# A change to a kernel

A Trainium2 kernel in raw Bass. Each change is traced through the code before it is run; then its result is given, and at the end why.

## The inputs

From the reference program:

~~~python
D_MODEL = 1024
BATCH = 1
SEQ = 256
DEPTH = 2
CHUNK = 64
EPS = 1e-6
SGU_BLOCK = 128
SGU_GROUPS = 8
SGU_WIDTH = D_MODEL // 2
SGU_GDIM = SGU_WIDTH // SGU_GROUPS
GDN_HEADS = 4
GDN_DK = 128
GDN_DV = 128
GDN_CONV = 4
GDN_QK = GDN_HEADS * GDN_DK
GDN_V = GDN_HEADS * GDN_DV
CONV_CH = 2 * GDN_QK + GDN_V
IN_EVEN = 2 * SGU_WIDTH + CONV_CH + GDN_V + 2 * GDN_HEADS
SPLITS_EVEN = (SGU_WIDTH, 2 * SGU_WIDTH, 2 * SGU_WIDTH + CONV_CH,
               2 * SGU_WIDTH + CONV_CH + GDN_V, 2 * SGU_WIDTH + CONV_CH + GDN_V + GDN_HEADS)
MIX_EVEN = SGU_WIDTH + GDN_V
SB_HEADS = 16
SB_DIM = D_MODEL // SB_HEADS
SB_BLOCK = 128
D_FF = 2816
N_EXPERTS = 8
TOP_K = 2
N_EVEN = (DEPTH + 1) // 2
N_ODD = DEPTH // 2
kernel_name = 'hybrid_sgu_gdn_stickbreak_moe_trunk'
~~~

The reference program's inputs, by name, type and shape:

~~~text
x: float32 [1, 256, 1024]
e_norm1: float32 [1, 1024]
e_w_in: float32 [1, 1024, 3080]
e_sgu_ln_g: float32 [1, 512]
e_sgu_ln_b: float32 [1, 512]
e_sgu_w: float32 [1, 8, 128, 128]
e_sgu_b: float32 [1, 8, 128]
e_conv_w: float32 [1, 4, 1536]
e_a_log: float32 [1, 4]
e_dt_bias: float32 [1, 4]
e_o_norm: float32 [1, 128]
e_w_out: float32 [1, 1024, 1024]
e_norm2: float32 [1, 1024]
e_ffn_w1: float32 [1, 1024, 2816]
e_ffn_w3: float32 [1, 1024, 2816]
e_ffn_w2: float32 [1, 2816, 1024]
o_norm1: float32 [1, 1024]
o_w_qkv: float32 [1, 1024, 3072]
o_w_out: float32 [1, 1024, 1024]
o_norm2: float32 [1, 1024]
o_router: float32 [1, 1024, 8]
o_moe_w1: float32 [1, 8, 1024, 2816]
o_moe_w3: float32 [1, 8, 1024, 2816]
o_moe_w2: float32 [1, 8, 2816, 1024]
final_norm: float32 [1024]
~~~

## The kernel

This version passes the check below. Parts that the changes do not touch are left out, as marked.

~~~python
import math
from collections import namedtuple
from contextlib import ExitStack
import concourse.bass as bass
from concourse import mybir
F32 = mybir.dt.float32
F32R = mybir.dt.float32r
I32 = mybir.dt.int32
ALU = mybir.AluOpType
ACT = mybir.ActivationFunctionType
# ... lines 11 to 17 stand in the diff
          o_w_out, o_norm2, o_router, o_moe_w1, o_moe_w3, o_moe_w2, final_norm, out):
    SEQ, D = x.shape[1], x.shape[2]
    TILES, DC = SEQ // P, D // P
# ... lines 21 to 23 left out
    H = e_a_log.shape[1]
# ... lines 25 to 27 left out
    CH = 64
    NCH = SEQ // CH
    U = H * TILES
    SB_H, SB_D = 16, 64
    FF = e_ffn_w1.shape[2]
    FC = FF // P
    NE = o_router.shape[2]
    CW = 256
    SLOTS, SMALL = P, 64
# ... lines 37 to 42 left out
    R_EVEN, RING, SPLITS = 5, 11, 3
    N_IN, N_OUT, N_QKV = 12, D // CW, 3 * D // CW
    N_QK = 2 * D // CW
    FG = FF // CW
# ... lines 47 to 49 left out
    A_WO = A_QKV + N_QKV
    A_MOE = A_WO + N_OUT
    assert PER % RING == 0 and PER % SPLITS == 0 and FG == 11
    HC = DC // 2
# ... lines 54 to 57 left out
    ITEM = {at_up(g, half): ("up", g, half) for g in range(FG) for half in range(2)}
# ... lines 59 to 72 left out
    HALF, HB = FF // 2, FC // 2
    UP_COLS = ((0, 512), (512, 512), (1024, HALF - 1024))
    def big(q):
        return q % 2 == 0
    PHASE = [(q, a) for q in range(NE) for a in range(2 if big(q) else 1)]
    PHASES = len(PHASE)
    LAST = [max(n for n in range(PHASES) if PHASE[n][0] == q) for q in range(NE)]
    WORK = [("up", 0), ("up", 1)]
# ... lines 81 to 101 stand in the diff
                n_raw += 1
# ... lines 103 to 133 stand in the diff
    ARRIVE_ON = [RING + k for k in range(ARRIVE - RING)] + sorted(range(RING), key=lambda s: dense_last[s])
    def arrive_sem(v):
        return ARRIVE_ON[v % ARRIVE]
    def arrive_base(k):
        return 0 if k >= RING else 32 * sum(slot_of(m) == k for m in range(A_MOE))
# ... lines 139 to 154 stand in the diff
            return e_w_in[0], w_in_cols[i]
        if i < A_FFN:
# ... lines 157 to 160 left out
    with ExitStack() as ctx:
        def sb(name, shape, dt=F32, stack=ctx):
            return stack.enter_context(nc.sbuf_tensor(name, shape, dt))
        def sem(name):
            return ctx.enter_context(nc.semaphore(name))
        PIECE = DC * CW
# ... lines 167 to 170 left out
        x_hi = sb("x_hi", [P, DC, SEQ], F32R)
        x_lo = sb("x_lo", [P, DC, SEQ], F32R)
# ... lines 173 to 183 stand in the diff
        level = sb("level", [P, LEVELS, P])
        iota = sb("iota", [P, P])
# ... lines 186 to 188 left out
        ba = sb("ba", [P, TILES, 2 * H])
# ... lines 190 to 197 stand in the diff
        mv = sb("mv", [P, TILES, 2])
# ... lines 199 to 229 left out
        def in_ring(lo, n):
            if lo < ARENAS[0][1]:
                return arena_a[:, lo:lo + n]
            return arena_c[:, lo - ARENAS[1][0]:lo - ARENAS[1][0] + n]
# ... lines 234 to 252 left out
        def over(start):
            at = [start]
            def put(name, shape, dt=F32):
                t = nc.alloc_sbuf_tensor_at(name, shape, dt, offset=at[0])
                at[0] += -(-4 * math.prod(shape[1:]) // 32) * 32
                return t
            return put, at
        put, end = over(level_at)
        sel_p = put("sel_p", [P, TILES, SLOTS])
        sel_w = put("sel_w", [P, TILES, SLOTS])
        back = put("back", [SLOTS, TILES, P])
        assert end[0] <= level_at + 4 * LEVELS * P
        y_exp = over(gain_at + 4 * D)[0]("y_exp", [SLOTS, D])
        put, end = over(x_at)
        xg_hi = put("xg_hi", [P, DC, SLOTS], F32R)
        xg_lo = put("xg_lo", [P, DC, SLOTS], F32R)
        u_act = put("u_act", [P, HALF])
        xg_raw = put("xg_raw", [P, DC, SMALL])
        assert end[0] <= gain_at
        put, end = over(odd_at)
        m_hi = [put(f"m_hi{k}", [P, HB, P], F32R) for k in range(2)]
        m_lo = [put(f"m_lo{k}", [P, HB, P], F32R) for k in range(2)]
        assert end[0] <= nc.sbuf_usable_end
        m_raw = [over(odd_at + 4 * HALF * k)[0](f"m_raw{k}", [P, HB, P]) for k in range(2)]
# ... lines 277 to 288 stand in the diff
        R7 = NE - 1
        rank4 = y_exp[:, 0:4 * R7 * R7].rearrange("p (k a b) -> p k a b", k=4, a=R7)
# ... lines 291 to 298 left out
        ps = ctx.enter_context(nc.psum_tensor("ps", [P, 8, 512], F32))
# ... lines 300 to 305 left out
        ring_in = [sem(f"ring_in{i}") for i in range(ARRIVE)]
        hi_done, lo_done, piece_used = sem("hi_done"), sem("lo_done"), sem("piece_used")
# ... lines 308 to 335 left out
        silu_done, act_ready, hT_done, hTh_ready, hTl_ready = (
            sem(n) for n in ("silu_done", "act_ready", "hT_done", "hTh_ready", "hTl_ready"))
# ... lines 338 to 344 left out
        prep_col, prep_done, gather_done, back_done, xgh_ready, xgl_ready, back_ready = (
            sem(n) for n in ("prep_col", "prep_done", "gather_done", "back_done", "xgh_ready", "xgl_ready", "back_ready"))
        y_act, y_vec, scat_done, scat_added = sem("y_act"), sem("y_vec"), sem("scat_done"), sem("scat_added")
        raw_used, gated_done, order_ready = sem("raw_used"), sem("gated_done"), sem("order_ready")
        out_ready, out_sem = sem("out_ready"), sem("out_sem")
        block = ctx.enter_context(nc.Block())
        PARTS = len(UP_COLS)
        ACT0, TURN0 = TILES * FG, FG
# ... lines 353 to 362 left out
        def turn_blocks(b):
# ... lines 364 to 370 stand in the diff
                p = STEPS[v - 1]
                if LAST[p.q] == p.n:
                    return p.q
            return None
        def used(eng, i, n=None):
            eng.wait_ge(piece_used, i + 1 if n is None else n * PER + (i + 1))
        def count(n, per, c):
            return c if n is None else n * per + c
        def product(pe, o, a_hi, a_lo, b_hi, b_lo, first, last):
            pe.matmul(o, a_hi, b_hi, start=first, stop=False)
            pe.matmul(o, a_hi, b_lo, start=False, stop=False)
            return pe.matmul(o, a_lo, b_hi, start=False, stop=last)
        @block.sync
        def _(sp):
# ... lines 385 to 408 left out
            for i in range(A_MOE):
# ... lines 410 to 414 left out
                if A_FFN <= i < A_QKV:
                    for m, w, rows, cs in item_sources(i - A_FFN, e_ffn_w1, e_ffn_w3, e_ffn_w2):
                        src = w[0, rows, cs]
                        if ITEM[i - A_FFN][0] == "up":
                            src = src.rearrange("(c p) n -> p c n", p=P)
# ... lines 420 to 426 stand in the diff
                    waited[0] = units
# ... lines 428 to 451 stand in the diff
                    for m, w, rows, cs in item_sources(p, o_moe_w1, o_moe_w3, o_moe_w2):
                        src = w[0][bass.ds(e, 1), rows, cs]
                        if ITEM[p][0] == "up":
                            src = src.rearrange("e (c p) n -> p (e c) n", p=P)
# ... lines 456 to 554 left out
        def _(act):
# ... lines 556 to 576 left out
            def split_hi(i, n=None):
                if n is None:
# ... lines 579 to 581 left out
                    slot = slots[i]
                else:
                    slot, turn = (i - A_ITEM) % RING, (i - A_ITEM) // RING
# ... lines 585 to 595 stand in the diff
            split_hi(1)
            act.wait_ge(ld_ba, 16)
            act.activation(ba_hi[:, :, :], w_ba[:, :, :], ACT.Copy).then_inc(bah_ready, 1)
# ... lines 599 to 776 left out
            head_hi(SB_H // 2 - 1)
# ... lines 778 to 787 stand in the diff
            def gathered(q):
                for b in range(2):
# ... lines 790 to 800 stand in the diff
                    act.wait_ge(hT_done, TURN0 + PARTS * n)
                for b, (c0, w) in enumerate(UP_COLS):
                    act.activation(u_act[:, c0:c0 + w], ps[:, b, 0:w], ACT.Silu).then_inc(silu_done, 1)
            def turned_hi(n, parts=range(PARTS)):
                for b in parts:
# ... lines 806 to 842 stand in the diff
                act.activation(y_exp[:, 512:D], ps[0:SLOTS, 1, :], ACT.Copy).then_inc(y_act, 1)
            def evac_xg(k):
                for b in range(2):
                    act.wait_ge(gather_done, k * 2 + (2 * NE + b + 1))
                    act.activation(x_hi[:, 4 * b:4 * b + 4, 0:SLOTS], ps[:, 6 + b, :].rearrange("p (c n) -> p c n", c=4),
                                   ACT.Copy).then_inc(xgh_ready, 1)
# ... lines 849 to 854 stand in the diff
                    evac_xg(it)
                    ffn(1, A_ITEM, ACT1, TURN1, 0, it, ALL_PARTS, {PER - 1: lambda: evac_y(it)})
# ... lines 857 to 859 left out
        def _(pe):
# ... lines 861 to 1221 left out
            def turn_up(n, parts=range(PARTS)):
                pe.wait_ge(act_ready, ACT0 + PARTS * (n + 1))
                for b in parts:
                    if n == 0 and b == 2:
                        pe.wait_ge(hTl_ready, TURN0 + 1)
# ... lines 1227 to 1314 stand in the diff
                    pe.wait_ge(hTl_ready, TURN0 + PARTS * (n + 1))
                    if st.q and (n == 0 or PHASE[n - 1][0] != st.q):
                        pe.wait_ge(y_act, st.q)
# ... lines 1318 to 1343 stand in the diff
                pe.wait_ge(prep_done, k * 2 + 2 * (NE + 1))
                pe.wait_ge(xgl_ready, k * 2 + 2 * NE)
# ... lines 1346 to 1379 left out
        def _(vec):
# ... lines 1381 to 1390 left out
            def norm(k, last=False, between=None):
# ... lines 1392 to 1398 left out
                if not last:
                    for b in range(4):
                        vec.wait_ge(xh_ready, 4 * k + b + 1)
                        cs = slice(2 * b, 2 * b + 2)
                        tt(x_lo[:, cs, :], ps[:, b, :].rearrange("p (c n) -> p c n", c=2), x_hi[:, cs, :].bitcast(F32),
                           ALU.subtract).then_inc(xl_ready, 1)
            def split_lo(i, n=None):
                vec.wait_ge(hi_done, count(n, PER, i + 1))
# ... lines 1407 to 1416 stand in the diff
                for k in range(KCONV - 1):
# ... lines 1418 to 1651 left out
            head_out(SB_H // 2 - 1)
# ... lines 1653 to 1660 stand in the diff
            vec.tensor_copy(logits_T, ps[0:NE, 6, 0:SEQ]).then_inc(lgT_ready, 1)
# ... lines 1662 to 1690 left out
            def places(q, source=nat):
                n = SLOTS if big(q) else SMALL
                for t in range(TILES):
                    ts(sel_p[:, t, 0:n], iota[:, 0:n], source[:, t, q:q + 1], source[:, 2 + t, q:q + 1], ALU.is_equal,
                       ALU.mult).then_inc(prep_done, 1)
            def places_gated(q, source=nat):
                n = SLOTS if big(q) else SMALL
                slot = iota[:, 0:n].unsqueeze(1).to_broadcast([P, SLOTS // n, n])
                for t in range(TILES):
                    ts(sel_w[:, t, :].rearrange("p (a n) -> p a n", n=n), slot, source[:, t, q:q + 1], source[:, 4 + t, q:q + 1],
                       ALU.is_equal, ALU.mult).then_inc(gated_done, 1)
# ... lines 1702 to 1709 left out
            for t in range(TILES):
# ... lines 1711 to 1719 stand in the diff
                e_of = iota[:, 0:R7].unsqueeze(2).to_broadcast([P, R7, R7])
                tt(rank4[:, 0], theirs, own_c, ALU.is_gt)
                tt(rank4[:, 1], theirs, own_c, ALU.is_equal)
# ... lines 1723 to 1733 stand in the diff
                after(vec.tensor_copy(tab[:, :, 0:1], nat[:, :, 0:1]))
                vec.tensor_copy(order_i[0:1, :], tab[0:1, 6, 0:NE]).then_inc(order_ready, 1)
            def list_items():
# ... lines 1737 to 1753 left out
            def gathered(q):
                for b in range(2):
                    vec.wait_ge(xgh_ready, 2 * q + b + 1)
                    src = ps[:, gather_bank(q, b), :]
                    if big(q):
# ... lines 1759 to 1766 stand in the diff
                    tt(u_act[:, c0:c0 + w], u_act[:, c0:c0 + w], ps[:, 3 + b, 0:w], ALU.mult).then_inc(act_ready, 1)
            def turned_lo(n, parts=range(PARTS)):
                for b in parts:
                    vec.wait_ge(hTh_ready, TURN0 + PARTS * n + b + 1)
                    blocks = turn_blocks(b)
# ... lines 1772 to 1837 stand in the diff
                vec.tensor_copy(col6[:, :, :, :], table[:, :, :, bass.ds(k, 1)]).then_inc(prep_col, 1)
                vec.wait_ge(prep_col, it + 1)
# ... lines 1840 to 1881 left out
def kernel(**inputs):
# ... lines 1883 to 1888 left out
    for name in _INS:
        a = _np.ascontiguousarray(inputs[name])
        arrays[f"in_{name}_dram"] = a
        args.append(nc.dram_tensor(f"in_{name}_dram", a.shape, _mybir.dt.from_np(a.dtype), kind="ExternalInput").ap())
    for i, (shape, dtype) in enumerate(_OUTS):
        dt = _mybir.dt.from_np(_np.dtype(dtype))
        args.append(nc.dram_tensor(f"out_{i}_dram", shape, dt, kind="ExternalOutput").ap())
# ... lines 1896 to 1899 left out
~~~

## The check

Each version is built for the chip and then run in the instruction-level simulator with its race detector on. The run must end, and the outputs must be finite and agree with the reference within bounds. A version can fail by a data race, a semaphore race, a deadlock, NaN or inf, wrong values, a read of memory that it has not written, or a refusal by the build. The simulator fills memory that was never written with NaN and refuses most reads of bytes that still belong to an earlier tile. The race detector takes semaphore waits and drains, with what follows from them, as order. Queue order serves between TensorE's matmuls and transposes, except in the row-tile case below; on another engine it does not order a compute instruction's write after an earlier compute instruction's read, whatever the distance. It also counts as data races, when nothing orders them, two engines on one PSUM bank and 32-partition quadrant, reads included; two matmuls from different row tiles of one tiling mode into one bank and quadrant; and two Pool instructions in which different Q7 cores both read or both write the same 16 partitions, the cores being counted from each operand's start partition. A wait on an engine's compute instruction covers its earlier compute instructions. Most reads of SBUF or PSUM bytes last written under another tensor's name are refused, padding included.

## Change 1, to the kernel above

~~~diff
--- before.py
+++ after.py
@@ -11,7 +11,8 @@
 AX = mybir.AxisListType
 P = 128
 EPS = 1e-6
-Step = namedtuple("Step", "kind n q a j hook part size big at ends")
+Step = namedtuple("Step", "kind n q a j part size big at ends pieces")
+Piece = namedtuple("Piece", "kind q a part size big last")
 EXP_LN = "natural_log_exp_and_others"
 def trunk(nc, x, e_norm1, e_w_in, e_sgu_ln_g, e_sgu_ln_b, e_sgu_w, e_sgu_b, e_conv_w, e_a_log,
           e_dt_bias, e_o_norm, e_w_out, e_norm2, e_ffn_w1, e_ffn_w3, e_ffn_w2, o_norm1, o_w_qkv,
@@ -81,21 +82,30 @@
     for n in range(2, PHASES):
         WORK += [("down", n - 2), ("up", n)]
     WORK += [("down", PHASES - 2), ("down", PHASES - 1)]
-    STEPS, n_big, n_raw = [], 0, 0
+    STEPS, PIECES, n_big, n_raw = [], [], 0, 0
+    def new_piece(*what):
+        PIECES.append(Piece(*what, None))
+        return len(PIECES) - 1
     for kind, n in WORK:
         q, a = PHASE[n]
+        todo = []
         if kind == "up":
-            todo = [Step(kind, n, q, a, j, None, (j // 2, j % 2), HALF if big(q) else FF, big(q), 0, False) for j in range(2 * DC)]
+            for j in range(2 * DC):
+                part, halves = (j // 2, j % 2), (a,) if big(q) else (0, 1)
+                on = [(new_piece(kind, q, half, part, HALF, big(q)), 0) for half in halves]
+                todo.append(Step(kind, n, q, a, j, part, HALF, big(q), 0, False, on))
         else:
-            todo = []
-            for half in ((a,) if big(q) else (0, 1)):
-                for j in range(0, HB, 2):
-                    at = len(todo)
-                    hook = at if big(q) else at // 2 if at % 2 == 0 else None
-                    todo.append(Step(kind, n, q, half, at, hook, (j, min(2, HB - j)), min(2, HB - j) * D, big(q), 0, False))
+            for half in (a,) if big(q) else (0, 1):
+                for j in range(HB):
+                    if j % 2 == 0:
+                        v = new_piece(kind, q, half, (j, min(2, HB - j)), min(2, HB - j) * D, big(q))
+                    todo.append(Step(kind, n, q, half, len(todo), j, D, big(q), 0, False, [(v, (j % 2) * D)]))
         todo[-1] = todo[-1]._replace(ends=True)
         for st in todo:
-            STEPS.append(st._replace(at=n_big if big(q) else n_raw))
+            at = n_big if big(q) else n_raw
+            STEPS.append(st._replace(at=at))
+            for v, _ in st.pieces:
+                PIECES[v] = PIECES[v]._replace(last=at)
             if big(q):
                 n_big += 1
             else:
@@ -103,31 +113,33 @@
     A_ITEM = A_MOE + n_big
     ARENAS = ((0, R_EVEN * DC * CW), (R_EVEN * DC * CW, RING * DC * CW))
     ARRIVE = 18
+    def claim(taken, lo, hi, mark):
+        over = [x for x in taken if x[0] < hi and lo < x[1]]
+        left = [x for x in taken if not (x[0] < hi and lo < x[1])]
+        for x in over:
+            if x[0] < lo:
+                left.append((x[0], lo, x[2]))
+            if hi < x[1]:
+                left.append((hi, x[1], x[2]))
+        taken[:] = left + [(lo, hi, mark)]
+        return [x[2] for x in over]
     def place_pieces():
         dense_end = {}
         for i in range(A_MOE):
             dense_end[slot_of(i)] = i
-        taken = [(slot * DC * CW, (slot + 1) * DC * CW, "unit", i) for slot, i in dense_end.items()]
+        taken = [(slot * DC * CW, (slot + 1) * DC * CW, (True, i)) for slot, i in dense_end.items()]
         at = slot_of(A_MOE) * DC * CW
         arena = 0 if at < ARENAS[0][1] else 1
         where = []
-        for st in STEPS:
-            if at + st.size > ARENAS[arena][1]:
+        for pc in PIECES:
+            if at + pc.size > ARENAS[arena][1]:
                 arena = 1 - arena
                 at = ARENAS[arena][0]
-            lo, hi = at, at + st.size
-            over = [x for x in taken if x[0] < hi and lo < x[1]]
-            taken = [x for x in taken if not (x[0] < hi and lo < x[1])]
-            for x in over:
-                if x[0] < lo:
-                    taken.append((x[0], lo, x[2], x[3]))
-                if hi < x[1]:
-                    taken.append((hi, x[1], x[2], x[3]))
-            units = max([x[3] + 1 for x in over if x[2] == "unit"], default=0)
-            raws = max([x[3] + 1 for x in over if x[2] == "raw"], default=0)
-            taken.append((lo, hi, "unit", A_MOE + st.at) if st.big else (lo, hi, "raw", st.at))
-            where.append((lo, units, raws))
-            at = hi
+            old = claim(taken, at, at + pc.size, (pc.big, (A_MOE if pc.big else 0) + pc.last))
+            units = max([i + 1 for unit, i in old if unit], default=0)
+            raws = max([i + 1 for unit, i in old if not unit], default=0)
+            where.append((at, units, raws))
+            at += pc.size
         return where
     WHERE = place_pieces()
     dense_last = {s: max(i for i in range(A_MOE) if slot_of(i) == s) for s in range(RING)}
@@ -139,16 +151,32 @@
     def arrive_count(v):
         return arrive_base(arrive_sem(v)) + 16 * (v // ARRIVE + 1)
     def arrive_end(k):
-        return arrive_base(k) + 16 * sum(arrive_sem(v) == k for v in range(len(STEPS)))
+        return arrive_base(k) + 16 * sum(arrive_sem(v) == k for v in range(len(PIECES)))
     seen_units = seen_raws = 0
-    for v, st in enumerate(STEPS):
+    for v, pc in enumerate(PIECES):
         seen_units, seen_raws = max(seen_units, WHERE[v][1]), max(seen_raws, WHERE[v][2])
         if v < ARRIVE:
             k = arrive_sem(v)
             assert k >= RING or seen_units > dense_last[k]
         else:
-            old = STEPS[v - ARRIVE]
-            assert (seen_units > A_MOE + old.at) if old.big else (seen_raws > old.at)
+            old = PIECES[v - ARRIVE]
+            assert (seen_units > A_MOE + old.last) if old.big else (seen_raws > old.last)
+    SPLIT_ROOM = SPLITS * DC * CW
+    def place_units():
+        taken = [((i % SPLITS) * DC * CW, (i % SPLITS + 1) * DC * CW, i) for i in range(A_MOE - SPLITS, A_MOE)]
+        at, spot, behind = (A_MOE % SPLITS) * DC * CW, {}, {}
+        step_of = {A_MOE + st.at: s for s, st in enumerate(STEPS) if st.big}
+        for s, st in enumerate(STEPS):
+            if not st.big:
+                continue
+            if at + st.size > SPLIT_ROOM:
+                at = 0
+            last = max(claim(taken, at, at + st.size, A_MOE + st.at))
+            spot[st.at] = (at, last)
+            behind.setdefault(step_of.get(last, last - A_MOE), []).append(s)
+            at += st.size
+        return spot, behind
+    SPOT, BEHIND = place_units()
     w_in_cols = [QKV0 + CW * i for i in range(6)] + [GATE0, GATE0 + CW] + [SGU_W, SGU_W + CW] + [0, CW]
     def projection(i):
         if i < A_OUT:
@@ -173,11 +201,13 @@
         gain_at = nc.sbuf_base
         gain = sb("gain", [P, 2, D])
         ident = sb("ident", [P, P])
+        ones_at = nc.sbuf_base
         ones = sb("ones", [P, P])
         masks_at = nc.sbuf_base
         neg_ones = sb("neg_ones", [P, P])
         tri_blk = sb("tri_blk", [P, P])
         blk_ones = sb("blk_ones", [P, P])
+        before_at = nc.sbuf_base
         before = sb("before", [P, P])
         neg_after = sb("neg_after", [P, P])
         level_at = nc.sbuf_base
@@ -190,8 +220,11 @@
         w_ba = sb("w_ba", [P, DC, 2 * H])
         ba_hi = sb("ba_hi", [P, DC, 2 * H], F32R)
         ba_lo = sb("ba_lo", [P, DC, 2 * H], F32R)
-        w_hi = [sb(f"w_hi{i}", [P, PIECE], F32R) for i in range(SPLITS)]
-        w_lo = [sb(f"w_lo{i}", [P, PIECE], F32R) for i in range(SPLITS)]
+        all_hi = sb("all_hi", [P, SPLITS * PIECE], F32R)
+        all_lo = sb("all_lo", [P, SPLITS * PIECE], F32R)
+        w_hi, w_lo = ([w[:, i * PIECE:(i + 1) * PIECE] for i in range(SPLITS)] for w in (all_hi, all_lo))
+        def unit(w, st):
+            return w[:, SPOT[st.at][0]:SPOT[st.at][0] + st.size]
         const = sb("const", [P, 4])
         eps_col, one_col, qscale_col = const[:, 0:1], const[:, 1:2], const[:, 2:3]
         bn = sb("bn", [P, TILES, 6])
@@ -277,12 +310,16 @@
         put, end = over(masks_at)
         logits = put("logits", [P, TILES, NE])
         r2 = put("r2", [P, 8, TILES, NE])
+        assert end[0] <= before_at
+        put, end = over(before_at)
         nat = put("nat", [P, 8, NE])
         tab = put("tab", [P, 8, NK])
         col6 = put("col6", [P, 3, TILES, 1])
         item_i = put("item_i", [1, 3, 8], I32)
         order_i = put("order_i", [1, 8], I32)
-        assert end[0] <= masks_at + 3 * 4 * P
+        assert end[0] <= level_at
+        y_small = over(ones_at)[0]("y_small", [P, 512])
+        back_last = over(level_at)[0]("back_last", [SLOTS, TILES, P])
         table = tab[:, 0:6, :].rearrange("p (k t) n -> p k t n", t=TILES)
         logits_T = back[0:NE, :, :].rearrange("p t n -> p (t n)")
         rt = y_exp[:, 0:3 * TILES * NE * NE].rearrange("p (k a b) -> p k a b", k=3, a=TILES * NE)
@@ -364,7 +401,15 @@
             return range(4 * b, min(4 * b + 4, HB))
         def gather_bank(q, b):
             return 6 + b if q == 0 else 3 + b
-        MOE_SCAT = (5, 0, 1, 2)
+        SCAT = {q: (5, 4, 0, 1) if big(q) else (2, 5, 4, 0) for q in range(NE - 1)}
+        SCAT[NE - 1] = (5, 0, 1, 2)
+        TURN_AT, GATHER_AT = {True: 3, False: 5}, 5
+        SCAT_AT = {0: ((10, (0, 1)), (12, (2, 3))), 1: ((17, (0, 1)), (19, (2, 3)))}
+        BACK_AT, LAST_BACK_AT = (7, 14), 20
+        SCATTERED = [0] + [q for k in range(1, NE // 2) for q in (2 * k, 2 * k - 1)] + [NE - 1]
+        NTH = {q: k for k, q in enumerate(SCATTERED)}
+        def scattered_in(q):
+            return [k for k in (q - 1, q - 2) if k >= 0] if q % 2 else []
         def finished_before(st):
             v = STEPS.index(st)
             if st.j == 0 and v and STEPS[v - 1].kind == "down":
@@ -420,7 +465,7 @@
                         sp.dma_start(destination(slots[i], i - A_FFN, m), src).then_inc(ring_in[slots[i]], 16)
                 else:
                     load_projection(i)
-            def load_step(v, st, e):
+            def load_piece(v, pc, e):
                 lo, units, raws = WHERE[v]
                 if units > waited[0]:
                     sp.wait_ge(lo_done, units)
@@ -428,24 +473,23 @@
                 if raws > waited[1]:
                     sp.wait_ge(raw_used, raws)
                     waited[1] = raws
-                if st.kind == "up":
-                    c, w = st.part
-                    cols = slice(st.a * HALF, (st.a + 1) * HALF) if st.big else slice(0, FF)
-                    src = (o_moe_w1, o_moe_w3)[w][0][bass.ds(e, 1), c * P:(c + 1) * P, cols].rearrange("e p n -> p (e n)")
-                    dst = in_ring(lo, st.size)
+                rows = slice(pc.a * HALF, (pc.a + 1) * HALF)
+                if pc.kind == "up":
+                    c, w = pc.part
+                    src = (o_moe_w1, o_moe_w3)[w][0][bass.ds(e, 1), c * P:(c + 1) * P, rows].rearrange("e p n -> p (e n)")
+                    dst = in_ring(lo, pc.size)
                 else:
-                    j, nb = st.part
-                    rows = slice(st.a * HALF, (st.a + 1) * HALF)
+                    j, nb = pc.part
                     src = o_moe_w2[0][bass.ds(e, 1), rows, :].rearrange("e (j p) d -> p (e j) d", p=P)[:, j:j + nb, :]
-                    dst = in_ring(lo, st.size).rearrange("p (j d) -> p j d", j=nb)
+                    dst = in_ring(lo, pc.size).rearrange("p (j d) -> p j d", j=nb)
                 sp.dma_start(dst, src).then_inc(ring_in[arrive_sem(v)], 16)
             waited, expert_of = [0, 0], {0: 0}
-            for v, st in enumerate(STEPS):
-                if st.q not in expert_of:
+            for v, pc in enumerate(PIECES):
+                if pc.q not in expert_of:
                     if len(expert_of) == 1:
                         sp.wait_ge(order_ready, 1)
-                    expert_of[st.q] = sp.value_load(order_i[0:1, st.q:st.q + 1], min_val=0, max_val=NE - 1)
-                load_step(v, st, expert_of[st.q])
+                    expert_of[pc.q] = sp.value_load(order_i[0:1, pc.q:pc.q + 1], min_val=0, max_val=NE - 1)
+                load_piece(v, pc, expert_of[pc.q])
             def load_item(it, e):
                 for p in range(PER):
                     sp.wait_ge(lo_done, sp.snap(it * PER + (A_ITEM + p - RING + 1)))
@@ -585,11 +629,11 @@
                     act.wait_ge(ring_in[slot], n * PER_SLOT + arrive_end(slot) + 32 * (turn + 1))
                     used(act, i - SPLITS, n)
                 act.activation(w_hi[i % SPLITS][:, :], ring[slot][:, :], ACT.Copy).then_inc(hi_done, 1)
-            def split_step_hi(v):
-                st, i = STEPS[v], A_MOE + STEPS[v].at
+            def split_step_hi(st):
+                (v, off), = st.pieces
                 act.wait_ge(ring_in[arrive_sem(v)], arrive_count(v))
-                used(act, i - SPLITS)
-                act.activation(w_hi[i % SPLITS][:, 0:st.size], in_ring(WHERE[v][0], st.size), ACT.Copy).then_inc(hi_done, 1)
+                used(act, SPOT[st.at][1])
+                act.activation(unit(all_hi, st), in_ring(WHERE[v][0] + off, st.size), ACT.Copy).then_inc(hi_done, 1)
             act.wait_ge(vec_own, 1)
             act.preload_act_table_set(EXP_LN)
             norm(0, between=lambda: split_hi(0))
@@ -778,10 +822,12 @@
             act.wait_ge(ld_wr, 16)
             act.activation(wr_hi[:, :, :], w_router[:, :, :], ACT.Copy).then_inc(wrh_ready, 1)
             split_hi(A_MOE - 1)
-            split_step_hi(0)
-            split_step_hi(1)
+            for b in (-3, -2):
+                for s in BEHIND.get(b, ()):
+                    split_step_hi(STEPS[s])
             norm(3)
-            split_step_hi(2)
+            for s in BEHIND[-1]:
+                split_step_hi(STEPS[s])
             act.wait_ge(r_d, 1)
             act.activation(r_small[:, 1], r_small[:, 0], ACT.Exp).then_inc(r_exp, 1)
             act.preload_act_table(ACT.Silu)
@@ -790,11 +836,11 @@
                     act.wait_ge(gather_done, 2 * q + b + 1)
                     src = ps[:, gather_bank(q, b), :]
                     if big(q):
-                        act.activation(xg_hi[:, 4 * b:4 * b + 4, :], src.rearrange("p (c n) -> p c n", c=4), ACT.Copy)\
-                            .then_inc(xgh_ready, 1)
+                        ins = act.activation(xg_hi[:, 4 * b:4 * b + 4, :], src.rearrange("p (c n) -> p c n", c=4), ACT.Copy)
                     else:
-                        act.activation(xg_raw[:, 4 * b:4 * b + 2, :], src[:, 0:2 * SMALL].rearrange("p (c n) -> p c n", c=2),
-                                       ACT.Copy).then_inc(xgh_ready, 1)
+                        ins = act.activation(xg_raw[:, 4 * b:4 * b + 4, :], src[:, 0:4 * SMALL].rearrange("p (c n) -> p c n", c=4),
+                                             ACT.Copy)
+                    ins.then_inc(xgh_ready, 1)
             def silu_up(n):
                 stepped(act, last_step("up", n))
                 if n:
@@ -806,37 +852,36 @@
                     act.wait_ge(hT_done, TURN0 + PARTS * n + b + 1)
                     blocks = turn_blocks(b)
                     src = ps[:, turn_bank(n, b), 0:P * len(blocks)].rearrange("p (j n) -> p j n", n=P)
-                    if big(PHASE[n][0]):
-                        dst = m_hi[n % 2][:, blocks[0]:blocks[-1] + 1, :]
-                    else:
-                        src, dst = src[:, 0:2, :], m_raw[n % 2][:, blocks[0]:blocks[0] + 2, :]
-                    act.activation(dst, src, ACT.Copy).then_inc(hTh_ready, 1)
+                    m = m_hi if big(PHASE[n][0]) else m_raw
+                    act.activation(m[n % 2][:, blocks[0]:blocks[-1] + 1, :], src, ACT.Copy).then_inc(hTh_ready, 1)
             def finished(q):
                 stepped(act, last_step("down", LAST[q]))
                 if big(q):
                     ins = act.activation(y_exp[:, 512:D], ps[:, 7, :], ACT.Copy)
                 else:
-                    ins = act.activation(y_exp[SMALL:P, 0:512], ps[SMALL:P, 6, :], ACT.Copy)
+                    ins = act.activation(y_small[SMALL:P, :], ps[SMALL:P, 6, :], ACT.Copy)
                 ins.then_inc(y_act, 1)
             gathered(0)
-            for v, st in enumerate(STEPS):
+            for s, st in enumerate(STEPS):
                 if finished_before(st) is not None:
                     finished(finished_before(st))
-                if st.kind == "up" and st.n == 1 and st.j == 0:
-                    silu_up(0)
-                    turned_hi(0, (0, 1))
-                if st.kind == "up" and st.n == 1 and st.j == 4:
-                    turned_hi(0, (2,))
+                if st.kind == "up" and st.n == 1:
+                    if st.j == 0:
+                        silu_up(0)
+                    if st.j == 3:
+                        turned_hi(0, (0, 1))
+                    if st.j == 7:
+                        turned_hi(0, (2,))
                 if st.kind == "down" and st.n + 1 < PHASES:
                     q = PHASE[st.n + 1][0]
-                    if st.hook == 0:
+                    if st.j == 0:
                         silu_up(st.n + 1)
-                    if st.hook == 1:
+                    if st.j == TURN_AT[st.big]:
                         turned_hi(st.n + 1)
-                    if st.hook == 2 and LAST[q] == st.n + 1 and q + 1 < NE:
+                    if st.j == GATHER_AT and LAST[q] == st.n + 1 and q + 1 < NE:
                         gathered(q + 1)
-                if v + SPLITS < len(STEPS) and STEPS[v + SPLITS].big:
-                    split_step_hi(v + SPLITS)
+                for k in BEHIND.get(s, ()):
+                    split_step_hi(STEPS[k])
             finished(NE - 1)
             def evac_y(n):
                 used(act, A_ITEM + PER - 1, n)
@@ -849,6 +894,7 @@
             act.wait_ge(items_ready, 1)
             n_more = act.value_load(item_i[0:1, 0, 0:1], min_val=0, max_val=7)
             with act.If(n_more > 0):
+                used(act, A_ITEM - 1)
                 with act.Fori(0, n_more) as it:
                     for p in range(SPLITS):
                         split_hi(A_ITEM + p, it)
@@ -1227,88 +1273,86 @@
                     for i, j in enumerate(turn_blocks(b)):
                         last = pe.transpose(ps[:, turn_bank(n, b), i * P:(i + 1) * P], u_act[:, j * P:(j + 1) * P], ident[:, :])
                     last.then_inc(hT_done, 1)
-            def way_back(q):
-                pe.wait_ge(gated_done, TILES * (q + 1))
-                if q:
-                    pe.wait_ge(scat_added, 4 * (q - 1) + 1)
+            def way_back(q, bank=3):
+                pe.wait_ge(gated_done, TILES * (NTH[q] + 1))
                 for t in range(TILES):
-                    last = pe.transpose(ps[0:SLOTS, 5, t * P:(t + 1) * P], sel_w[:, t, :], ident[:, :])
+                    last = pe.transpose(ps[0:SLOTS, bank, t * P:(t + 1) * P], sel_w[:, t, :], ident[:, :])
                 last.then_inc(back_done, 1)
             def scatter(q, parts=range(4)):
-                pe.wait_ge(hTl_ready, TURN0 + PARTS * min(LAST[q] + 3, PHASES))
-                pe.wait_ge(back_ready, q + 1)
+                k = NTH[q]
+                pe.wait_ge(back_ready, k + 1)
                 pe.wait_ge(y_act, q + 1)
                 pe.wait_ge(y_vec, q + 1)
+                turn = back_last if q == NE - 1 else back
                 for m in parts:
+                    if not big(q) and q < NE - 1 and m:
+                        pe.wait_ge(scat_added, 4 * (k - 1) + m)
                     t, hf = m // 2, m % 2
                     if big(q):
-                        a, y = back[:, t, :], y_exp[:, hf * 512:(hf + 1) * 512]
+                        a, y = turn[:, t, :], y_exp[:, hf * 512:(hf + 1) * 512]
                     else:
                         rows = slice(hf * SMALL, (hf + 1) * SMALL)
-                        a, y = back[rows, t, :], y_exp[rows, 0:512]
-                    mm(ps[:, MOE_SCAT[m], :], a, y, start=True, stop=True).then_inc(scat_done, 1)
-            def up_step(v, st):
+                        a, y = turn[rows, t, :], y_small[rows, :]
+                    mm(ps[:, SCAT[q][m], :], a, y, start=True, stop=True).then_inc(scat_done, 1)
+            def up_step(st):
                 (c, w), o = st.part, 3 * st.part[1]
                 if st.big:
-                    i = A_MOE + st.at
-                    pe.wait_ge(lo_done, i + 1)
-                    hi, lo = w_hi[i % SPLITS], w_lo[i % SPLITS]
+                    pe.wait_ge(lo_done, A_MOE + st.at + 1)
+                    hi, lo = unit(all_hi, st), unit(all_lo, st)
                     for b, (c0, n) in enumerate(UP_COLS):
                         last = product(pe, ps[:, o + b, 0:n], xg_hi[:, c, :], xg_lo[:, c, :], hi[:, c0:c0 + n], lo[:, c0:c0 + n],
                                        c == 0, c == DC - 1)
                     last.then_inc(piece_used, 1)
                     return
-                pe.wait_ge(ring_in[arrive_sem(v)], arrive_count(v))
-                raw = in_ring(WHERE[v][0], st.size)
+                for v, _ in st.pieces:
+                    pe.wait_ge(ring_in[arrive_sem(v)], arrive_count(v))
+                raw = [in_ring(WHERE[v][0], HALF) for v, _ in st.pieces]
                 for b, (c0, n) in enumerate(UP_COLS):
                     for a in range(2):
-                        last = mm(ps[a * SMALL:(a + 1) * SMALL, o + b, 0:n], xg_raw[:, c, :], raw[:, a * HALF + c0:a * HALF + c0 + n],
+                        last = mm(ps[a * SMALL:(a + 1) * SMALL, o + b, 0:n], xg_raw[:, c, :], raw[a][:, c0:c0 + n],
                                   start=(c == 0), stop=(c == DC - 1))
                 last.then_inc(raw_used, 1)
-            def down_step(v, st):
-                j0, nb = st.part
+            def down_step(st):
+                j = st.part
+                first, end = st.a == 0 and j == 0, st.a == 1 and j == HB - 1
                 if st.big:
-                    i = A_MOE + st.at
-                    pe.wait_ge(lo_done, i + 1)
-                    for k in range(nb):
-                        j = j0 + k
-                        for hf in range(2):
-                            cs = slice(k * D + hf * 512, k * D + (hf + 1) * 512)
-                            last = product(pe, ps[:, 6 + hf, :], m_hi[st.n % 2][:, j, :], m_lo[st.n % 2][:, j, :],
-                                           w_hi[i % SPLITS][:, cs], w_lo[i % SPLITS][:, cs],
-                                           st.a == 0 and j == 0, st.a == 1 and j == HB - 1)
+                    pe.wait_ge(lo_done, A_MOE + st.at + 1)
+                    hi, lo = unit(all_hi, st), unit(all_lo, st)
+                    for hf in range(2):
+                        cs = slice(hf * 512, (hf + 1) * 512)
+                        last = product(pe, ps[:, 6 + hf, :], m_hi[st.n % 2][:, j, :], m_lo[st.n % 2][:, j, :], hi[:, cs], lo[:, cs],
+                                       first, end)
                     last.then_inc(piece_used, 1)
                     return
+                (v, off), = st.pieces
                 pe.wait_ge(ring_in[arrive_sem(v)], arrive_count(v))
-                raw = in_ring(WHERE[v][0], st.size)
-                for k in range(nb):
-                    j = j0 + k
-                    for hf in range(2):
-                        last = mm(ps[hf * SMALL:(hf + 1) * SMALL, 6, :], m_raw[st.n % 2][:, j, st.a * SMALL:(st.a + 1) * SMALL],
-                                  raw[:, k * D + hf * 512:k * D + (hf + 1) * 512],
-                                  start=(st.a == 0 and j == 0), stop=(st.a == 1 and j == HB - 1))
+                raw = in_ring(WHERE[v][0] + off, D)
+                for hf in range(2):
+                    last = mm(ps[hf * SMALL:(hf + 1) * SMALL, 6, :], m_raw[st.n % 2][:, j, st.a * SMALL:(st.a + 1) * SMALL],
+                              raw[:, hf * 512:(hf + 1) * 512], start=first, stop=end)
                 last.then_inc(raw_used, 1)
             def before_up(st):
                 q, n = st.q, st.n
+                if n == 0:
+                    if st.j < 2:
+                        pe.wait_ge(xgl_ready, st.j + 1)
+                    return
+                if n == 1:
+                    if st.j == 0:
+                        pe.wait_ge(silu_done, ACT0 + PARTS)
+                    if st.j == 1:
+                        pe.wait_ge(act_ready, ACT0 + PARTS)
+                    if st.j == 3:
+                        turn_up(0, (0, 1))
+                    if st.j == 7:
+                        turn_up(0, (2,))
+                    return
                 if st.j == 0:
-                    if n == 0:
-                        pe.wait_ge(xgl_ready, 1)
-                        return
-                    if n == 1:
-                        turn_up(0, (0, 1))
-                        return
                     pe.wait_ge(xgl_ready, 2 * (q + 1))
                     pe.wait_ge(hTl_ready, TURN0 + PARTS * n)
-                    done = sum(LAST[k] + 1 <= n - 2 for k in range(NE))
+                    done = sum(len(scattered_in(PHASE[k][0])) for k in range(n - 1))
                     if done:
                         pe.wait_ge(scat_added, 4 * done)
-                    turned = sum(LAST[k] <= n - 2 for k in range(NE))
-                    if turned:
-                        pe.wait_ge(back_ready, turned)
-                if n == 0 and st.j == 1:
-                    pe.wait_ge(xgl_ready, 2)
-                if n == 1 and st.j == 4:
-                    turn_up(0, (2,))
             def before_down(st):
                 n, after = st.n, st.n + 1
                 if st.j == 0:
@@ -1318,26 +1362,29 @@
                         pe.wait_ge(y_vec, st.q)
                 if after < PHASES:
                     q = PHASE[after][0]
-                    if st.hook == 1:
+                    if st.j == TURN_AT[st.big]:
                         turn_up(after)
-                    if st.hook == 2 and LAST[q] == after and q + 1 < NE:
+                    if st.j == GATHER_AT and LAST[q] == after and q + 1 < NE:
                         gather(q + 1)
-                if n and LAST[PHASE[n - 1][0]] == n - 1:
-                    if st.hook == 3:
-                        scatter(PHASE[n - 1][0], (0, 1))
-                    if st.hook == 4:
-                        scatter(PHASE[n - 1][0], (2, 3))
-                if st.hook == 5 and LAST[st.q] == n:
-                    way_back(st.q)
+                for k, q in enumerate(scattered_in(st.q)):
+                    if st.j == BACK_AT[k]:
+                        way_back(q)
+                    for at, parts in SCAT_AT[k]:
+                        if st.j == at:
+                            if k == 0 and parts[0] == 2 and after < PHASES:
+                                pe.wait_ge(hTl_ready, TURN0 + PARTS * (after + 1))
+                            scatter(q, parts)
+                if st.q == NE - 1 and st.j == LAST_BACK_AT:
+                    way_back(NE - 1)
             gather(0)
             pe.wait_ge(counts_read, 1)
-            for v, st in enumerate(STEPS):
+            for st in STEPS:
                 if st.kind == "up":
                     before_up(st)
-                    up_step(v, st)
+                    up_step(st)
                 else:
                     before_down(st)
-                    down_step(v, st)
+                    down_step(st)
             pe.wait_ge(scat_added, 4 * (NE - 1))
             scatter(NE - 1)
             def gather_item(k):
@@ -1407,10 +1454,10 @@
                 slot = slots[i] if n is None else (i - A_ITEM) % RING
                 tt(w_lo[i % SPLITS][:, :], ring[slot][:, :], w_hi[i % SPLITS][:, :].bitcast(F32),
                    ALU.subtract).then_inc(lo_done, 1)
-            def split_step_lo(v):
-                st, i = STEPS[v], A_MOE + STEPS[v].at
-                vec.wait_ge(hi_done, i + 1)
-                tt(w_lo[i % SPLITS][:, 0:st.size], in_ring(WHERE[v][0], st.size), w_hi[i % SPLITS][:, 0:st.size].bitcast(F32),
+            def split_step_lo(st):
+                (v, off), = st.pieces
+                vec.wait_ge(hi_done, A_MOE + st.at + 1)
+                tt(unit(all_lo, st), in_ring(WHERE[v][0] + off, st.size), unit(all_hi, st).bitcast(F32),
                    ALU.subtract).then_inc(lo_done, 1)
             def conv(i):
                 vec.wait_ge(act_evac, i + 1)
@@ -1653,8 +1700,9 @@
             vec.wait_ge(wrh_ready, 1)
             tt(wr_lo[:, :, :], w_router[:, :, :], wr_hi[:, :, :].bitcast(F32), ALU.subtract).then_inc(wrl_ready, 1)
             split_lo(A_MOE - 1)
-            split_step_lo(0)
-            split_step_lo(1)
+            for b in (-3, -2):
+                for s in BEHIND.get(b, ()):
+                    split_step_lo(STEPS[s])
             add_banks(2, ATT_OUT_BANKS, A_MOE - 1)
             norm(3)
             vec.wait_ge(lgt_done, 1)
@@ -1711,9 +1759,9 @@
                 after(ts(r2[:, 6, t], r2[:, 1, t], r_small[:, 3, t:t + 1], None, ALU.mult))
                 after(stt(nat[:, 4 + t, :], r2[:, 2, t], r_small[:, 4, t:t + 1], r2[:, 6, t], ALU.mult, ALU.add))
             places_gated(0)
-            def rank_experts():
+            cnt = nat[:, 7, 1:NE]
+            def compare_counts():
                 vec.wait_ge(counts_read, 1)
-                cnt = nat[:, 7, 1:NE]
                 theirs = cnt.unsqueeze(1).to_broadcast([P, R7, R7])
                 own_c = cnt.unsqueeze(2).to_broadcast([P, R7, R7])
                 f_of = iota[:, 0:R7].unsqueeze(1).to_broadcast([P, R7, R7])
@@ -1723,11 +1771,13 @@
                 vec.tensor_copy(rank_at[:, 0:R7 + 1].rearrange("p (a b) -> p a b", b=2)[:, :, 0], iota[:, 3:R7])
                 vec.tensor_copy(rank_at[:, 0:R7 + 1].rearrange("p (a b) -> p a b", b=2)[:, 0:3, 1], iota[:, 0:3])
                 after(tt(rank4[:, 2], f_of, e_of, ALU.is_lt))
+            def rank_experts():
                 after(tt(rank4[:, 1], rank4[:, 1], rank4[:, 2], ALU.mult))
                 after(tt(rank4[:, 0], rank4[:, 0], rank4[:, 1], ALU.add))
                 after(vec.tensor_reduce(rank_of, rank4[:, 0], AX.X, ALU.add))
                 after(tt(rank4[:, 3], rank_of.unsqueeze(1).to_broadcast([P, R7, R7]),
                          rank_at[:, 0:R7].unsqueeze(2).to_broadcast([P, R7, R7]), ALU.is_equal))
+            def order_table():
                 after(tt(moved, nat[:, :, 1:NE].unsqueeze(2).to_broadcast([P, 8, R7, R7]),
                          rank4[:, 3].unsqueeze(1).to_broadcast([P, 8, R7, R7]), ALU.mult))
                 vec.tensor_reduce(tab[:, :, 1:NE], moved, AX.X, ALU.add)
@@ -1759,8 +1809,7 @@
                         tt(xg_lo[:, 4 * b:4 * b + 4, :], src.rearrange("p (c n) -> p c n", c=4),
                            xg_hi[:, 4 * b:4 * b + 4, :].bitcast(F32), ALU.subtract).then_inc(xgl_ready, 1)
                     else:
-                        vec.tensor_copy(xg_raw[:, 4 * b + 2:4 * b + 4, :],
-                                        src[:, 2 * SMALL:4 * SMALL].rearrange("p (c n) -> p c n", c=2)).then_inc(xgl_ready, 1)
+                        vec.sem_inc(xgl_ready, 1)
             def gate_up(n):
                 for b, (c0, w) in enumerate(UP_COLS):
                     vec.wait_ge(silu_done, ACT0 + PARTS * n + b + 1)
@@ -1772,66 +1821,79 @@
                     src = ps[:, turn_bank(n, b), 0:P * len(blocks)].rearrange("p (j n) -> p j n", n=P)
                     if big(PHASE[n][0]):
                         bs = slice(blocks[0], blocks[-1] + 1)
-                        ins = tt(m_lo[n % 2][:, bs, :], src, m_hi[n % 2][:, bs, :].bitcast(F32), ALU.subtract)
+                        tt(m_lo[n % 2][:, bs, :], src, m_hi[n % 2][:, bs, :].bitcast(F32), ALU.subtract).then_inc(hTl_ready, 1)
                     else:
-                        ins = vec.tensor_copy(m_raw[n % 2][:, blocks[2]:blocks[-1] + 1, :], src[:, 2:, :])
-                    ins.then_inc(hTl_ready, 1)
-            def back_out(q):
-                vec.wait_ge(back_done, q + 1)
-                vec.tensor_copy(back[:, :, :].rearrange("p t n -> p (t n)"), ps[0:SLOTS, 5, 0:SEQ]).then_inc(back_ready, 1)
+                        vec.sem_inc(hTl_ready, 1)
+            def back_out(q, bank=3):
+                vec.wait_ge(back_done, NTH[q] + 1)
+                turn = back_last if q == NE - 1 else back
+                vec.tensor_copy(turn[:, :, :].rearrange("p t n -> p (t n)"), ps[0:SLOTS, bank, 0:SEQ]).then_inc(back_ready, 1)
             def finished(q):
                 stepped(vec, last_step("down", LAST[q]))
                 if big(q):
                     ins = vec.tensor_copy(y_exp[:, 0:512], ps[:, 6, :])
                 else:
-                    ins = vec.tensor_copy(y_exp[0:SMALL, 0:512], ps[0:SMALL, 6, :])
+                    ins = vec.tensor_copy(y_small[0:SMALL, :], ps[0:SMALL, 6, :])
                 ins.then_inc(y_vec, 1)
             def add_out(q, parts=range(4)):
                 for m in parts:
                     t, hf = m // 2, m % 2
                     cs = slice(hf * 512, (hf + 1) * 512)
-                    vec.wait_ge(scat_done, 4 * q + m + 1)
-                    tt(h[:, t, cs], h[:, t, cs], ps[:, MOE_SCAT[m], :], ALU.add).then_inc(scat_added, 1)
+                    vec.wait_ge(scat_done, 4 * NTH[q] + m + 1)
+                    tt(h[:, t, cs], h[:, t, cs], ps[:, SCAT[q][m], :], ALU.add).then_inc(scat_added, 1)
             gathered(0)
-            split_step_lo(2)
-            for v, st in enumerate(STEPS):
+            for s in BEHIND[-1]:
+                split_step_lo(STEPS[s])
+            for s, st in enumerate(STEPS):
                 if finished_before(st) is not None:
                     finished(finished_before(st))
                 if st.kind == "up" and st.n == 0:
-                    if st.j == 1:
+                    if st.j == 2:
+                        compare_counts()
+                    if st.j == 5:
                         rank_experts()
+                    if st.j == 8:
+                        order_table()
+                    if st.j == 11:
+                        places(1, tab)
+                if st.kind == "up" and st.n == 2 and st.j == 0:
+                    list_items()
+                if st.kind == "up" and st.n == 1:
+                    if st.j == 0:
+                        gate_up(0)
                     if st.j == 3:
-                        places(1, tab)
-                    if st.j == 5:
-                        list_items()
-                if st.kind == "up" and st.n == 1 and st.j == 0:
-                    gate_up(0)
-                    turned_lo(0, (0, 1))
-                if st.kind == "up" and st.n == 1 and st.j == 4:
-                    turned_lo(0, (2,))
+                        turned_lo(0, (0, 1))
+                    if st.j == 7:
+                        turned_lo(0, (2,))
                 if st.kind == "down":
-                    n, following = st.n, st.n + 1
+                    following = st.n + 1
                     if following < PHASES:
                         q = PHASE[following][0]
-                        if st.hook == 0:
+                        if st.j == 0:
                             gate_up(following)
-                        if st.hook == 1:
+                        if st.j == TURN_AT[st.big]:
                             turned_lo(following)
-                        if st.hook == 2 and LAST[q] == following and q + 1 < NE:
+                        if st.j == GATHER_AT and LAST[q] == following and q + 1 < NE:
                             gathered(q + 1)
                             if q + 2 < NE:
                                 places(q + 2, tab)
-                    if n and LAST[PHASE[n - 1][0]] == n - 1:
-                        if st.hook == 3:
-                            add_out(PHASE[n - 1][0], (0, 1))
-                        if st.hook == 4:
-                            add_out(PHASE[n - 1][0], (2, 3))
-                    if st.hook == 5 and LAST[st.q] == n:
-                        back_out(st.q)
-                        if st.q + 1 < NE:
-                            places_gated(st.q + 1, tab)
-                if v + SPLITS < len(STEPS) and STEPS[v + SPLITS].big:
-                    split_step_lo(v + SPLITS)
+                    for k, q in enumerate(scattered_in(st.q)):
+                        if k == 0 and st.j == 1 and q:
+                            places_gated(q, tab)
+                        if st.j == BACK_AT[k]:
+                            back_out(q)
+                        for at, parts in SCAT_AT[k]:
+                            if st.j == at:
+                                add_out(q, parts)
+                        if k == 1 and st.j == SCAT_AT[0][1][0]:
+                            places_gated(q, tab)
+                    if st.q == NE - 1:
+                        if st.j == SCAT_AT[1][1][0]:
+                            places_gated(NE - 1, tab)
+                        if st.j == LAST_BACK_AT:
+                            back_out(NE - 1)
+                for k in BEHIND.get(s, ()):
+                    split_step_lo(STEPS[k])
             finished(NE - 1)
             add_out(NE - 1)
             def prep_item(it, k):
~~~

### Trace

1. Hunks in order.
 - Step loses `hook`, gains `pieces`; new `Piece`. Small up steps get two pieces; down steps now take one 128-row block each, two sharing a piece.
 - `claim`, `place_pieces` by piece; `place_units` adds `SPOT`, `BEHIND` over the 6144-element split buffers.
 - `w_hi`/`w_lo` become views of `all_hi`/`all_lo`.
 - Overlays: `nat`, `tab`, `col6`, `item_i`, `order_i` move to `before_at`; `y_small` at `ones_at`; `back_last` at `level_at`.
 - Tables `SCAT`, `TURN_AT`, `GATHER_AT`, `SCAT_AT`, `BACK_AT`, `NTH`.
 - SP: `load_piece`. ACT, PE, DVE: splits run from `BEHIND`, turn/gather/scatter hooks move, `vec.sem_inc` replaces copies, scatter order changes.

2. Sizes. HALF = 1408, HB = 11, D = 1024, DC = 8, PIECE = 2048. SPLIT_ROOM = 6144. Ring = 11 × 2048 = 22528, in arenas of 10240 and 12288. Phases: expert 0 is n=0,1; expert 1 is n=2; expert 2 is n=3,4; and so on to n=11. WORK is up0, up1, down0, up2, down1, up3, down2, up4, down3, ... A small down phase has 22 steps, 22 × 1024 = 22528 elements.

3. Overlays. `ones`, `neg_ones`, `tri_blk`, `blk_ones` are 4 × 512 = 2048 bytes, exactly `y_small`. `logits` and `r2` take 576 bytes under it; their printed use is routing, before `finished(1)`. The old assertion fitted all seven tables in 1536 bytes, so `tab` was at most 544; now 416 + 544 = 960 fits 1024. `back_last` covers `sel_p`, whose last read in this stretch, `gather(7)`, precedes `way_back(7)` by the `xgh_ready` wait. Both `y_small` halves are written by `finished` before `scatter` waits on `y_act` and `y_vec`. Late readers of `ones` would be in omitted lines.

4. Scatter order. `scattered_in`: 1→[0], 3→[2,1], 5→[4,3], 7→[6,5]; `SCATTERED` = 0,2,1,4,3,6,5,7 agrees. `places_gated` runs 0, 2 (j=1), 1 (j=12), ..., 7 (j=19): same order. Do banks clash between the two scatters of one phase? Small banks (2,5,4,0) follow big (5,4,0,1); parts 1, 2, 3 wait `4 * (k - 1) + m`, which is the add that emptied 5, 4, 0. Bank 2 is free after the `hTl_ready` wait at j=12. Row halves of a small scatter go to different banks. `back` is rewritten at j=14 after both `add_out` calls waited on `scat_done`. Closed.

5. `vec.sem_inc(hTl_ready, 1)`: can it pass an earlier subtraction's increment? A sequencer increment does not wait for engine work, as the Trainium skill's PSUM page warns. Here it follows a wait on `hTh_ready`, reached only after PE passed `hTl_ready` for the previous turn in `before_down`. The earlier increments have landed. `xgl_ready` likewise: PE waited for 1 and 2 during up0. Closed.

6. Is the split order the step order, as `hi_done >= A_MOE + st.at + 1` needs? The start value `A_MOE % SPLITS` depends on omitted lines; starting at 4096, U1 sits at 4096, U2 at 0, U3 at 1408, U4 at 2816, U5 at 4224 and U6 at 0. Owners displaced are −3, −2, −1, U1, U1, U2, then a lag of 4. Downs: D1 displaces U29, D2 U30, D6 and D7 D1, D8 D2, D12 D6. The owners do not decrease. In a steady up phase four units of 1408 fit a lap (5632) whatever the start, so each up unit displaces the one 4 back.

7. When does ACT run a split? `behind.setdefault(step_of.get(last, ...))` keys it to the displaced big step, counting big steps only, and `for k in BEHIND.get(s, ())` runs at the end of that iteration. The removed rule `STEPS[v + SPLITS].big` counted all steps. So does a split now wait for a piece lying beyond a whole small phase?

8. First crossing: down0, up2 (small), down1. D12 is down1's first step and is split behind D6, which is down0 j=5. By then ACT has run `turned_hi(1)` at j=3 and `gathered(1)` at j=5, ahead of the split in the same iteration. PE finishes D7 to D11, whose splits came earlier, and then runs all of up2, whose waits (`xgl_ready` 4, `hTl_ready`) are already met. up2's 45056 elements drain through the ring and D12's piece arrives. No cycle here.

9. Second crossing: up3, down2 (small, expert 1), up4. up3 is U33 to U48 and up4 starts at U49. With lag 4, U49 to U52 are split behind U45 to U48, that is at up3 j=12 to 15. `split_step_hi` waits `act.wait_ge(ring_in[arrive_sem(v)], arrive_count(v))` for up4's first four pieces. Only after these does ACT reach down2 j=0 and `silu_up(3)`. DVE is equally held in `split_step_lo` by `hi_done` before `gate_up(3)`.

10. How far does PE get without `silu_up(3)`? It finishes up3, whose units were split earlier, and runs down2 j=0 to 4 (`y_act` 1 came from `finished(0)` at up3 j=0). At j=5, `if st.j == TURN_AT[st.big]` with `False: 5` calls `turn_up(3)`, and `pe.wait_ge(act_ready, ACT0 + PARTS * (n + 1))` needs `gate_up(3)`. PE stops with `raw_used` = 16 + 5 = 21.

11. Can SP load U52's piece by then? down2's pieces are blocks (0,1), (2,3), (4,5), (6,7), (8,9), (10), twice. After j=4 only the first two are finished; the third has `last` at j=5 (raw index 21, so a wait for 22). Still held: 22528 − 4096 = 18432. U49 to U52 add 4 × 1408 = 5632. Total 24064, against a ring of 22528, before any waste at an arena end.

12. Could the overlap fall on something already free? Some piece among these claims bytes of an earlier one among them. Coming back to U49's own bytes would need a pass through the other arena, at least 10240 elements, so the displaced piece belongs to down2, third or later. `sp.wait_ge(raw_used, raws)` then asks for at least 22. SP loads in order, so U52's piece does not arrive, wherever the start offset lies. Had U49 and U50 arrived, ACT would still stop by U52.

13. The cycle: ACT at up3 j=12..15 waits for `ring_in`; SP waits for `raw_used >= 22`; PE before down2 j=5 waits for `act_ready`; DVE waits for `hi_done` from ACT. No other printed increment serves these counts.

14. Remaining places. The item loop's added `used(act, A_ITEM - 1)` covers the unaligned last spots. Operands keep legal memories: PE writes PSUM, ACT and DVE copy out to SBUF.

15. The overlays, scatter banks and counts close, with no earlier wrong read found. The wait cycle of steps 9 to 13 holds on every schedule and comes before any output, so the forecast is a hang in the MoE phase at expert 1's down projection.

Verdict before the run: it deadlocks (chance of passing: 6 in 100).

### Result

The version deadlocked.

~~~text
DeadlockException: Deadlock detected!
simulate(): machine quiescent with 54 timeline(s) still parked — deadlock:
  core 0 I-11946: parked on SemWait { wait: SyncWait { sync_type: semaphore, id: 129, ant_name: Some("hi_done"), wait_mode: sem_ge_imm, wait_value: Some(137), wait_reg: None }, receive_overhead_ns: 7 }
  core 0 I-12817: parked on SemWait { wait: SyncWait { sync_type: semaphore, id: 96, ant_name: Some("barrier_Pool_Activation_PE_DVE_SP_gather"), wait_mode: sem_ge_imm, wait_value: Some(4), wait_reg: None }, receive_overhead_ns: 8 }
  core 0 I-3164: parked on SemWait { wait: SyncWait { sync_type: semaphore, id: 114, ant_name: Some("ring_in3"), wait_mode: sem_ge_imm, wait_value: Some(352), wait_reg: None }, receive_overhead_ns: 4 }
[cut]
~~~

## Trying a fix

Steps 9 to 13 found this cycle. The cut message parks a `hi_done` wait at 137, likely DVE in `split_step_lo` for up4's second unit if `A_MOE` is 65; the `ring_in3` wait for 352 is likely ACT's. Splits must not run far ahead across a small phase.

~~~diff
--- before.py
+++ after.py
@@ -174,5 +174,5 @@
             last = max(claim(taken, at, at + st.size, A_MOE + st.at))
             spot[st.at] = (at, last)
-            behind.setdefault(step_of.get(last, last - A_MOE), []).append(s)
+            behind.setdefault(max(step_of.get(last, last - A_MOE), s - 2 * SPLITS), []).append(s)
             at += st.size
         return spot, behind
~~~

Both engines read `BEHIND`, so up4's first four splits move to down2 j=16 to 19, after `silu_up(3)` and the turn at j=5. The key stays nondecreasing, below s and never before the displaced owner; keys −3 to −1 survive. After j=16 only 5120 elements of down2 remain held, so up4's first four pieces fit the ring. Down splits after a small up phase move into it, where PE needs no ACT hook. A fault in the later scatters or overlays may still be hidden. Chance of passing: 83 in 100.

The patched version passed the check.

The run confirms that later splits break the cycle, a cure on both engines; it was not run on a chip. The splits still run ahead of use. Given up is some early splitting: D12 moves from down0 j=5 to up2 j=10, though step 8 found no cycle there. The lag of `2 * SPLITS` steps is set by hand, not derived from the ring's bytes. Taking `A_MOE` as 65 and naming the parked queues were guesses at left-out lines.

## Why change 1 failed

The rule comes from the code: ACT and DVE each run their program in order, so a wait in an early trip must be satisfiable without work that the same queue does later. Before the change, `STEPS[v + SPLITS].big` looked three steps ahead, small ones included, so no split crossed a small phase. A chip would hang too: the Trainium skill's page on hangs lists unsatisfiable semaphore waits.

The trace in hindsight. The trace's forecast was right. Steps 9 to 13 decided it and hold. Step 12's "by U52" is a safe bound: with 4096 elements free, U51 would already overflow without arena waste, and the run's `hi_done` count points to U50 if `A_MOE` is 65. Step 6's start at 4096 and step 3's late readers of `ones` rest on left-out lines; the lag of 4 does not need that start. The closings of steps 3 to 5 lie mostly past the stall, but the patched version keeps those lines and passed.

To carry over. When prefetch work in an engine's in-order loop is re-keyed to the buffer it overwrites, check for each moved item that its input's load does not wait on consumer steps that need later work of that same loop; here, count the ring's bytes across an interleaved phase that skips the buffer.
